# A change to a kernel

A Trainium2 kernel in raw Bass. Each change is traced through the code before it is run; then its result is given, and at the end why.

## The inputs

From the reference program:

~~~python
D_MODEL = 1024
BATCH = 1
SEQ = 1024
DEPTH = 1
N_ATTN_HEADS = 8
HEAD_DIM = 64
ATTN_WIDTH = N_ATTN_HEADS * HEAD_DIM
CONV_GROUPS = 8
CONV_WIDTH = 512
CONV_K = 3
D_FF = 4 * D_MODEL
PLE_DIM = 256
Q_BLOCK = 128
EPS = 1e-6
SPLIT_SIZES = (ATTN_WIDTH, ATTN_WIDTH, ATTN_WIDTH, CONV_WIDTH, CONV_WIDTH, CONV_WIDTH, D_MODEL, D_MODEL)
SPLIT_POINTS = tuple(int(v) for v in np.cumsum(SPLIT_SIZES)[:-1])
D_IN = sum(SPLIT_SIZES)
DEPTH_2 = 2
N_MEM = 256
BLOCK_Q = 128
MIX_WIDTH = D_MODEL
MEM_WIDTH = D_MODEL // 4
MAIN_WIDTH = MIX_WIDTH - MEM_WIDTH
MEM_HEADS = 4
MEM_DIM = MEM_WIDTH // MEM_HEADS
MLA_V = 64
MLA_HEADS = MAIN_WIDTH // MLA_V
MLA_NOPE = 64
MLA_ROPE = 32
MLA_QK = MLA_NOPE + MLA_ROPE
Q_LORA = 384
KV_LORA = 256
ROPE_THETA = 10000.0
MAX_POS_OFFSET = 4096
FOX_DIM = 64
FOX_HEADS = MAIN_WIDTH // FOX_DIM
N_A = (DEPTH_2 + 1) // 2
N_B = DEPTH_2 // 2
A_IN = Q_LORA + KV_LORA + MLA_ROPE + MEM_WIDTH + MIX_WIDTH
_drawn_inputs = setup_inputs
def setup_inputs(seed=0):
    out = dict(first_inputs(seed))
    for name, value in second_inputs(seed + 1).items():
        if name != "x":
            out[name + "_2"] = value
    return out
def setup_inputs(seed=0):
    import zlib
    import numpy as np
    out = dict(_drawn_inputs(seed))
    spreads = {}
    factors = {'g_ple': 8.0,
     'norm_pre_2': 5.145,
     'norm_post_2': 7.744,
     'mem_norm_2': 8.0,
     'q_norm_a_2': 8.0,
     'kv_norm_a_2': 8.0}
    for name, (base, spread) in spreads.items():
        noise = np.random.default_rng([zlib.crc32(name.encode()), seed]).standard_normal(out[name].shape)
        drawn = base * np.exp(spread * noise) if base else spread * noise
        out[name] = __import__('jax').numpy.asarray(drawn.astype(out[name].dtype))
    for name, factor in factors.items():
        out[name] = (out[name] * factor).astype(out[name].dtype)
    return out
~~~

## The kernel

This version passes the check below. Parts that the changes do not touch are left out, as marked.

~~~python
from contextlib import ExitStack
import numpy as np
import concourse.bass as bass
from concourse import mybir
F32 = mybir.dt.float32
F32R = mybir.dt.float32r
I32 = mybir.dt.int32
ALU = mybir.AluOpType
ACT = mybir.ActivationFunctionType
AX = mybir.AxisListType
P = 128
S = 1024
D = 1024
KT = D // P
HALF = 512
N_MEM = 256
EPS = 1e-6
SB_PAIRS = 4
# ... lines 19 to 25 left out
SCALE_MLA = 96.0 ** -0.5
# ... lines 27 to 38 left out
V_QN, V_KVN = 80, 83
# ... lines 40 to 47 left out
TOTAL_SLABS = sum(N_SLABS.values())
class Tally:
    def __init__(self):
        self.counts = {}
    def now(self, what):
        return self.counts.get(what if isinstance(what, str) else id(what), 0)
    def take(self, what, k=1):
        before = self.now(what)
        self.counts[what if isinstance(what, str) else id(what)] = before + k
        return before
    def next(self, what, k=1):
        return self.take(what, k) + k
def program(nc, wall, vecs, consts, xt, pt, memt, pos, spill_x, spill_o, spill_out, spill_gate, out):
    ctx = ExitStack()
    def sb(name, shape, dt):
        return ctx.enter_context(nc.sbuf_tensor(name, shape, dt))
    def sem(name):
        return ctx.enter_context(nc.semaphore(name))
# ... lines 66 to 75 left out
    wh = sb("wh", [P, 2, KT, P], F32R)
    wl = sb("wl", [P, 2, KT, P], F32R)
    with nc.sbuf_tensor("xold_t", [P, KT, S], F32) as xold_t, nc.sbuf_tensor("z_t", [P, KT, S], F32) as z_t:
        pass
    with ExitStack() as second:
        qa2_h, qa2_l, ka2_h, ka2_l = (second.enter_context(nc.sbuf_tensor(n, [P, S], F32R))
# ... lines 82 to 86 left out
    hh = sb("hh", [P, KT, S], F32R)
    hl = sb("hl", [P, KT, S], F32R)
# ... lines 89 to 92 left out
    def at(unit, name, shape, dt, extra=0):
        with ExitStack() as s:
            if unit or extra:
                s.enter_context(nc.sbuf_tensor(name + "_below", [P, unit * UNIT // 4 + extra // 4], F32))
            t = s.enter_context(nc.sbuf_tensor(name, shape, dt))
        return t
# ... lines 99 to 129 left out
    row_sb = at(26, "row_sb", [P, S], F32)
    fr, ff = at(24, "fr", [P, S], F32), at(25, "ff", [P, S], F32)
    p_t = at(16, "p_t", [P, 2, S], F32)
    p_h, p_l = at(20, "p_h", [P, 2, S], F32R), at(16, "p_l", [P, 2, S], F32R)
    pp = [at(u, f"pp{u}", [P, S], F32)[:, :] for u in (18, 19, 22, 23)] + [y_t[:, k, :] for k in range(4)]
    pg = [at(u, f"pg{u}", [P, S], F32) for u in (20, 12)]
# ... lines 136 to 141 stand in the diff
    km_l = [at(18 + 2 * i, f"km_l{i}", [P, 2, N_MEM], F32R, 2048) for i in range(2)]
    vm_h = [at(19 + 2 * i, f"vm_h{i}", [P, 2, 2 * P], F32R) for i in range(2)]
    vm_l = [at(19 + 2 * i, f"vm_l{i}", [P, 2, 2 * P], F32R, 2048) for i in range(2)]
    prob = [[at(16, "prob00", [P, S], F32), at(17, "prob01", [P, S], F32)],
            [at(22, "prob10", [P, S], F32), at(23, "prob11", [P, S], F32)]]
    pt_h = [at(24 + i, f"pt_h{i}", [P, HALF], F32R) for i in range(2)]
# ... lines 148 to 150 left out
    cq_t, ckv_t = at(3, "cq_t", [P, 3, S], F32), at(6, "ckv_t", [P, 2, S], F32)
    cq_h, cq_l = at(0, "cq_h", [P, 3, S], F32R), at(8, "cq_l", [P, 3, S], F32R)
    ckv_h, ckv_l = at(11, "ckv_h", [P, 2, S], F32R), at(13, "ckv_l", [P, 2, S], F32R)
    qa_h, qa_l = at(3, "qa_h", [P, S], F32R), at(4, "qa_l", [P, S], F32R)
    ka_h, ka_l = at(5, "ka_h", [P, S], F32R), at(6, "ka_l", [P, S], F32R)
# ... lines 156 to 162 left out
    trig = at(18, "trig", [P, S], F32)
    qf = at(19, "qf", [P, S], F32)
# ... lines 165 to 176 left out
    gt, gt_late = ([at(u + i, f"gt{u + i}", [P, S], F32) for i in range(2)] for u in (1, 16))
    go = [at(22 + i, f"go{i}", [P, S], F32) for i in range(4)]
    ps = ctx.enter_context(nc.psum_tensor("ps", [P, 2, S], F32))
# ... lines 180 to 182 left out
    init_in, p_in, m_in, pos_in, xold_in = map(sem, ("init_in", "p_in", "m_in", "pos_in", "xold_in"))
    x_in = [sem(f"x_in{k}") for k in range(KT)]
    raw_in, out_in = [sem(f"raw_in{i}") for i in range(2)], [sem(f"out_in{i}") for i in range(4)]
    ot_out, spill_done, end_out = map(sem, ("ot_out", "spill_done", "end_out"))
    w_high, w_split, slab_begun, work_done = map(sem, ("w_high", "w_split", "slab_begun", "work_done"))
    work_free = [sem(f"work_free{i}") for i in range(2)]
    act_end, dve_end, act_chain, dve_chain = map(sem, ("act_end", "dve_end", "act_chain", "dve_chain"))
    const_ready = sem("const_ready")
    high_ready, tile_ready, tile_split = map(sem, ("high_ready", "tile_ready", "tile_split"))
    sq_ready, sq_used, rt_ready, rs_ready = map(sem, ("sq_ready", "sq_used", "rt_ready", "rs_ready"))
    msq_ready, macc_ready, mstat_done = map(sem, ("msq_ready", "macc_ready", "mstat_done"))
    nt_ready, nh_ready, norm_ready = map(sem, ("nt_ready", "nh_ready", "norm_ready"))
    upd_ready, final_ready = map(sem, ("upd_ready", "final_ready"))
    ln_ready, sp_ready, sph_ready, spl_ready = map(sem, ("ln_ready", "sp_ready", "sph_ready", "spl_ready"))
    tri_done, d_ready, pwh_ready, pwl_ready = map(sem, ("tri_done", "d_ready", "pwh_ready", "pwl_ready"))
    av_done, oh_ready, o_ready = map(sem, ("av_done", "oh_ready", "o_ready"))
    abs_ready, ea_ready, pw_ready, rest_done = map(sem, ("abs_ready", "ea_ready", "pw_ready", "rest_done"))
    z_done, z_free, piece_done, piece_free = map(sem, ("z_done", "z_free", "piece_done", "piece_free"))
    op_left, o_in = map(sem, ("op_left", "o_in"))
# ... lines 202 to 207 stand in the diff
    ls_ready, inv_ready, ot_made = map(sem, ("ls_ready", "inv_ready", "ot_made"))
    q_done, kv_done, vt_done = map(sem, ("q_done", "kv_done", "vt_done"))
    qh_ready, ql_ready, kvf_ready, kh_ready, kl_ready, vh_ready, vl_ready = \
        map(sem, ("qh_ready", "ql_ready", "kvf_ready", "kh_ready", "kl_ready", "vh_ready", "vl_ready"))
    fox_ready, fpiece_done, fpiece_free = map(sem, ("fox_ready", "fpiece_done", "fpiece_free"))
    fq_ready, fk_ready, fbias_ready, fqx_ready, fkx_ready, fvh_ready, fvl_ready = \
        map(sem, ("fq_ready", "fk_ready", "fbias_ready", "fqx_ready", "fkx_ready", "fvh_ready", "fvl_ready"))
    gate_out, gate_in = [sem(f"gate_out{i}") for i in range(2)], sem("gate_in")
    silu_ready = sem("silu_ready")
    block = ctx.enter_context(nc.Block())
    def barrier(eng, t, me):
        eng.drain().then_inc(me, 1)
        n = t.next("end")
        eng.wait_ge(act_end, n)
        eng.wait_ge(dve_end, n)
    SB_UNITS = []
# ... lines 224 to 256 left out
    HEAD_TILES = [(c, kb, max(kb * P - c * HALF, 0)) for c in range(2) for kb in range(4 * c + 4)]
# ... lines 258 to 265 left out
    FOX_PARTS = {a + i: (piece, *ks) for a, piece in ((0, "v"), (9, "q"), (16, "k"))
# ... lines 267 to 305 left out
    def _(pool):
        def split(s, slab_words):
            loaded, begun, high = slab_words
            pool.wait_ge(raw_in[s], loaded)
            if begun is not None:
                pool.wait_ge(slab_begun, begun)
            pool.tensor_tensor(wh[:, s, :, :], raw[:, s, :, :], ones.unsqueeze(1).broadcast_to([P, KT, P]), ALU.mult).then_inc(w_high, 1)
            pool.wait_ge(w_high, high)
            pool.tensor_tensor(wl[:, s, :, :], raw[:, s, :, :], wh[:, s, :, :].bitcast(F32), ALU.subtract).then_inc(w_split, 1)
# ... lines 315 to 319 left out
        if TOTAL_SLABS % 2:
            last = TOTAL_SLABS - 1
            split(0, (8 * last + 16, last, last + 1))
    @block.tensor
    def _(pe):
        t = Tally()
        def work():
            w = t.take("work")
            if w >= 2:
                pe.wait_ge(work_free[w % 2], w // 2)
            return w, w % 2
        def evacuated(w):
            pe.wait_ge(work_free[w % 2], w // 2 + 1)
        def slab():
            s = t.take("slab")
            pe.wait_ge(w_split, s + 1)
            t.fresh = True
            return s % 2
        def proj(w, sl, ks, rh, rl, n=S, ready=None, read=None):
            halves = [(a, min(a + HALF, n)) for a in range(0, n, HALF)]
            for i, k in enumerate(ks):
                if ready:
                    ready(i)
                for j, (lw, r) in enumerate(((wh, rh), (wh, rl), (wl, rh))):
                    for a, b in halves:
                        m = pe.matmul(ps[:, w, a:b], lw[:, sl, k, :], r[:, i, a:b],
                                      start=(i == 0 and j == 0), stop=(i == len(ks) - 1 and j == 2))
                        if t.fresh:
                            m.then_inc(slab_begun, 1)
                            t.fresh = False
                if read is not None and k != ks[-1]:
                    m.then_inc(read, 1)
            m.then_inc(work_done, 1)
        def product(ks, rh, rl, n=S, ready=None, sl=None, read=None):
            sl = slab() if sl is None else sl
# ... lines 355 to 389 stand in the diff
                m = pe.transpose(ps[:, slot, j * P:(j + 1) * P], src[:, j * P:(j + 1) * P], ident)
                if j == 0 and slab_next:
                    m.then_inc(slab_begun, 1)
            m.then_inc(work_done, 1)
            return w
        def clear_sums(bank):
            pe.matmul(ob[:, bank, 0:8], zero_r[:, :].bitcast(F32), ones[:, 0:8], start=True, stop=True, skip_group_check=True)
        def column_sums(src, n, bank):
            for j in range(n // P):
                m = pe.matmul(ob[:, bank, j:j + 1], src[:, j * P:(j + 1) * P], ones[:, 0:1],
                              start=False, stop=True, skip_group_check=True)
            return m
        def square_sums(k, ktiles, n, bank=0):
            pe.wait_ge(sq_ready, t.next(sq_ready))
            if k == 0:
                clear_sums(bank)
            column_sums(sq[t.take("sq") % 2], n, bank).then_inc(sq_used, 1)
        def tile_sums(ktiles, n, bank=0):
# ... lines 408 to 410 left out
            if ktiles > 2:
                pe.wait_ge(sq_used, first + ktiles - 1)
                column_sums(acc if ktiles == KT else cq_acc, n, bank)
            for i in range(first + max(ktiles - 1, 0) if ktiles > 2 else first, first + ktiles):
                pe.wait_ge(sq_ready, i + 1)
                column_sums(sq[i % 2], n, bank).then_inc(sq_used, 1)
        def sums_so_far(ktiles, late, bank=0):
# ... lines 418 to 420 left out
            pe.wait_ge(sq_used, t.sq_first + ktiles - late)
            column_sums(acc, S, bank)
        def late_sum(k, bank=0):
            pe.wait_ge(sq_ready, t.sq_first + k + 1)
            column_sums(sq[(t.sq_first + k) % 2], S, bank).then_inc(sq_used, 1)
        def with_late_sums(wait_tile, bank=0):
            def ready(k):
                if k == KT - 2:
                    sums_so_far(KT, 2, bank)
                elif k == KT - 1:
                    late_sum(KT - 2, bank)
                    late_sum(KT - 1, bank)
                wait_tile(k)
            return ready
        def norm_row(n, slab_next=False):
            pe.wait_ge(rs_ready, t.next(rs_ready))
            for j in range(n // P):
                m = pe.transpose(row[:, j * P:(j + 1) * P], rs[:, j:j + 1].broadcast_to([P, P]), ident)
                if j == 0 and slab_next:
                    m.then_inc(slab_begun, 1)
            m.then_inc(row_done, 1)
# ... lines 442 to 448 left out
        def norm_tiles(ktiles):
            base = t.take(norm_ready, ktiles)
            return lambda i: pe.wait_ge(norm_ready, base + i + 1)
# ... lines 452 to 454 left out
        ready = norm_tiles(KT)
# ... lines 456 to 483 left out
        def logits(u):
            pair, chunk, kb, first, n = SB_UNITS[u]
# ... lines 486 to 507 left out
        def av(u):
            pair, chunk, kb, first, n = SB_UNITS[u]
# ... lines 510 to 523 left out
        two_products(hh, hl, ready, begun=False)
# ... lines 525 to 551 left out
        for m in range(KT):
            product(range(KT), hh, hl)
            product(range(KT), hh, hl)
            sl = slab()
            product(range(4), o_h, o_l, sl=sl, ready=(lambda i: pe.wait_ge(o_in, 32)) if m == 0 else None)
# ... lines 557 to 562 left out
        ready = from_split(KT)
        with_sums(lambda m: product(range(KT), hh, hl, ready=ready if m == 0 else None))
        norm_row(S, slab_next=True)
        split_ready = norm_tiles(KT)
        def ready(k):
            square_sums(k, KT, S)
            split_ready(k)
        nch = FF // FF_CHUNK
        for c in range(nch + 1):
# ... lines 572 to 577 left out
            if c > 0:
                b = t.take(tile_split, 2)
                for q in range(2):
                    sl = slab()
                    for m in range(4):
                        product([2 * m, 2 * m + 1], f_h[(c - 1) % 2], f_l[(c - 1) % 2], sl=sl,
                                ready=(lambda i: pe.wait_ge(tile_split, b + i + 1)) if q == m == 0 else None)
        ready = from_split(2)
        for m in range(KT):
            if m % 4 == 0:
                sl = slab()
            product([2 * (m % 4), 2 * (m % 4) + 1], p_h, p_l, sl=sl, ready=ready)
            ready = None
            if m == 0:
                tile_sums(KT, S)
# ... lines 593 to 599 stand in the diff
            if m == 2:
                pe.wait_ge(macc_ready, 1)
                clear_sums(1)
                column_sums(m_acc, N_MEM, 1).then_inc(mstat_done, 1)
        mready, ready = norm_tiles(KT), norm_tiles(KT)
        product(range(KT), hh, hl, ready=with_late_sums(ready))
        product(range(KT), hh, hl, ready=lambda i: norm_row(S) if i == 1 else None)
        for layer in range(2):
# ... lines 608 to 615 stand in the diff
                keys = keys_of(c)
                w, slot = work()
                q0 = c * 256 + qi * P
                q, k = q_of(h), k_of(h)
                parts = [(q[0], k[0], rows), (q[0], k[1], rows), (q[1], k[0], rows)]
                parts = [(l[0:rows, q0:q0 + P], r, n_rows) for l, r, n_rows in parts]
                if bias:
                    if qi == 0:
                        pe.wait_ge(ahead_ready, t.next(ahead_ready))
                    parts.append((bias[0][:, q0:q0 + P], bias[1], P))
                for a, b in widths(keys):
                    masked = causal and b == keys
                    for j, (l, r, n_rows) in enumerate(parts):
# ... lines 629 to 633 left out
                m.then_inc(work_done, 1)
            def turn(n, j):
                if j == 0:
                    pe.wait_ge(pn_ready, t.next(pn_ready, 2))
# ... lines 638 to 640 left out
                for kbl in range(2):
                    for qi in range(2):
                        kb = 2 * j + kbl
# ... lines 644 to 647 left out
            def values(n, g, j):
# ... lines 649 to 654 left out
                last = j == keys_of(c) // 256 - 1
                for kbl in range(2):
                    kb = 2 * j + kbl
# ... lines 658 to 680 left out
        def memory_attention(layer, ready):
            if layer:
                two_products(hh, hl, ready)
            attend(4, MEMORY[layer], lambda piece, group: product(range(KT), hh, hl),
                   lambda h: [q[:, h % 2, :] for q in pads[h // 2]], lambda h: (km_h[layer][:, h // 2, :], km_l[layer][:, h // 2, :]),
                   lambda h, kb: (vm_h[layer][:, kb, h * 64:h * 64 + 64], vm_l[layer][:, kb, h * 64:h * 64 + 64]),
                   P, lambda c: N_MEM, False)
        def gates():
            for m in range(KT):
                product(range(KT), hh, hl)
        def output(two):
            ready = from_split(KT)
            if two:
                pe.matmul(aux[:, 0, 0:8], zero_r[:, :].bitcast(F32), ones[:, 0:8], start=True, stop=True,
                          skip_group_check=True).then_inc(slab_begun, 1)
                two_products(y_h, y_l, ready)
            for m in range(2 if two else 0, KT):
                product(range(KT), y_h, y_l, ready=ready if m == 0 else None)
            tile_sums(KT, S)
# ... lines 700 to 714 stand in the diff
        neg_q = neg_r[:, 0, 0:P]
        def latent_product(sl, ks, first, last, rh, rl, at_k):
            for k in ks:
                for j, (lw, r) in enumerate(((wh, rh), (wh, rl), (wl, rh))):
                    for a in (0, HALF):
                        m = pe.matmul(ps[:, 1, a:a + HALF], lw[:, sl, k, :], r[:, k - at_k, a:a + HALF],
                                      start=(k == first and j == 0), stop=(k == last and j == 2))
                        if t.fresh:
                            m.then_inc(slab_begun, 1)
                            t.fresh = False
# ... lines 725 to 735 left out
        def latent_kv(h):
# ... lines 737 to 741 left out
            latent_product(state["slab"], [3, 4], 3, 4, ckv_h, ckv_l, 3).then_inc(kv_done, 1)
# ... lines 743 to 747 left out
        def softmax(heads, max_operands, max_ready, parts, parts_ready, value_operands, value_ready, dgs):
# ... lines 749 to 761 left out
            def scores(u):
                h, i = divmod(u, N_HT)
                c, kb, n0 = HEAD_TILES[i]
# ... lines 765 to 779 left out
            def values(u):
                h, i = divmod(u, N_HT)
                c, kb, n0 = HEAD_TILES[i]
                g, last = 2 * h + c, kb == 4 * c + 3
# ... lines 784 to 829 left out
        norm_stats(KT, S, slab_next=True)
        ready = norm_tiles(KT)
# ... lines 832 to 864 left out
        maximum, scores, values = softmax(
            heads, lambda h: (fqb[h % 2], fkb[h % 2]), fox_max_ready,
            lambda h: [(fkb[h % 2], fqb[h % 2]), (fkx[h % 2], fqx[h % 2])], fox_parts_ready,
            lambda h, kb: (fv1[h % 2][:, kb, :], fvl[:, h % 2, kb, :]), lambda h: pe.wait_ge(fvl_ready, h + 1), fdg)
        for piece in ("q", "k", "v", "vt"):
            fox_part(piece, 0, KT, 0)
        for step in range(-FOX_AHEAD, heads * N_HT + AV_LAG):
# ... lines 872 to 877 left out
            part, pair = fox_step(step, FOX_PARTS)
# ... lines 879 to 887 left out
    LO, HI = slice(0, 64), slice(64, P)
    @block.scalar
    def _(act):
        t = Tally()
        def work():
            w = t.take("work")
            act.wait_ge(work_done, w + 1)
            return w, w % 2
        def skip(n=1):
            t.take("work", n)
        def evacuated(w):
            act.wait_ge(work_free[w % 2], w // 2 + 1)
        def chain(ins):
            ins.then_inc(act_chain, 1)
            act.wait_ge(act_chain, t.next(act_chain))
        def copy(out_, in_, scale=1.0):
            return act.activation(out_, in_, ACT.Copy, scale=scale)
        def take_out(dst, func=ACT.Copy, n=S, **kw):
            w, slot = work()
            act.activation(dst, ps[:, slot, 0:n], func, **kw).then_inc(work_free[slot], 1)
            return w
        def square(src, n=S):
            i = t.take(sq_used)
# ... lines 911 to 918 stand in the diff
                if ready:
                    ready(k)
                square(src[:, k, :], n)
            roots(n, d)
        def take_out_with_square(dst):
            w, slot = work()
            square(ps[:, slot, :])
            copy(dst, ps[:, slot, :]).then_inc(work_free[slot], 1)
        def norm_tiles(ktiles, n, dst, between=None, tmp=nt):
            for k in range(ktiles):
                act.wait_ge(nt_ready, t.next(nt_ready))
                copy(dst[:, k, :], tmp[k % 2][:, 0:n]).then_inc(nh_ready, 1)
                if between:
                    between(k)
# ... lines 933 to 935 left out
        def q_pair(q):
            w, slot = work()
            copy(q[LO, 0, :], ps[LO, slot, :], SCALE_64)
            copy(q[HI, 1, :], ps[HI, slot, :], SCALE_64).then_inc(high_ready, 1)
# ... lines 940 to 943 left out
        def sb_take(piece, pair, slot, free):
            if piece == "q":
                q = pads[pair % 2][0]
                copy(q[LO, 0, :], ps[LO, slot, :], SCALE_64)
                copy(q[HI, 1, :], ps[HI, slot, :], SCALE_64).then_inc(high_ready, 1)
            elif piece == "k":
                copy(ks[pair % 2][0][:, :], ps[:, slot, :]).then_inc(high_ready, 1)
            elif piece == "v":
                copy(vts[pair % 2][:, :], ps[:, slot, :]).then_inc(free, 1)
            else:
                copy(vs[pair % 2][0][:, :, :], ps[:, slot, :].rearrange("p (k f) -> p k f", k=8)).then_inc(high_ready, 1)
# ... lines 955 to 1007 left out
        for part in range(2):
# ... lines 1009 to 1037 left out
        for c in range(nch + 1):
# ... lines 1039 to 1049 left out
            elif c == nch:
                act.wait_ge(work_done, t.now("work"))
                act.dma_start(p_t[:, :, :], pt.rearrange("(k p) s -> p k s", p=P)).then_inc(p_in, 16)
                for m in range(KT):
# ... lines 1054 to 1056 left out
                    if m == 2:
                        act.wait_ge(p_in, 16)
                        for k in range(2):
                            copy(p_h[:, k, :], p_t[:, k, :]).then_inc(high_ready, 1)
# ... lines 1061 to 1063 left out
        for k, projected in enumerate(((1, 2), (3, 4), (5,), (6,), (7,), (), (), ())):
# ... lines 1065 to 1068 left out
            act.activation(hh[:, k, :], x_t[:, k, :], ACT.Identity, scale=vcol(V_PLE + k)).then_inc(nh_ready, 1)
# ... lines 1070 to 1075 left out
        def a_high(k):
            if k < KT - 1:
                act.wait_ge(gate_tile, k + 1)
            act.activation(hh[:, k, :], x_t[:, k, :], ACT.Identity, scale=vcol(V_PRE2 + k)).then_inc(nh_ready, 1)
# ... lines 1080 to 1102 left out
        square(x_t[:, KT - 1, :])
        spilled = [0]
        def spill():
            act.dma_start(spill_x, x_t[:, :, :]).then_inc(spill_done, 16)
            spilled[0] += 16
        spill()
        roots(S, D)
        def q_high(i):
            w = t.take("work")
            evacuated(w)
# ... lines 1113 to 1128 stand in the diff
                g = t.take("pt")
                act.wait_ge(pt_done, g + 1)
                copy(pt_h[g % 2][:, :], aux[:, g % 2, :]).then_inc(pth_ready, 1)
            for now, before, piece, following in attention_steps(heads, pieces):
                groups = keys_of(before % 4) // 256 if before is not None else 0
                for i in range(2):
                    if i < groups:
                        turned()
                    if now is not None:
                        keys = keys_of(now % 4)
                        w = t.take("work")
                        j = (2 * now + i) % 4
                        act.wait_ge(nm_ready, t.next(nm_ready))
                        act.activation(prob[now % 2][i][:, 0:keys], ps[:, w % 2, 0:keys], ACT.Exp, bias=nm[:, j:j + 1],
# ... lines 1143 to 1147 left out
                if before is not None:
                    h, c = divmod(before, 4)
                    rows = (LO, HI)[h % 2]
                    o = t.take("oa")
                    act.wait_ge(oa_done, o + 1)
                    if c == 0 and h % 2 == 0:
                        if t.now(ot_out) > 0:
                            act.wait_ge(ot_out, t.now(ot_out))
                    copy(ot[rows, c * 256:(c + 1) * 256], ob[0:64, o % 2, 0:256]).then_inc(oa_taken, 1)
                    if c == 3 and h % 2 == 1:
                        act.wait_ge(oa_taken, t.now("oa"))
                        act.dma_start(spill_out[tile_of(h // 2)], ot[:, :]).then_inc(ot_out, 16)
# ... lines 1160 to 1170 left out
        def gate_to_dram(m, tiles=gt):
            i = t.take("gates")
            w = t.take("work")
            evacuated(w)
            act.dma_start(spill_gate[m], tiles[i % 2][:, :]).then_inc(gate_out[i % 2], 16)
        def gates_from_dram():
            for i in range(2):
                act.wait_ge(gate_out[i], 8 * t.now("gates"))
            act.dma_start(gate_t[:, :, :], spill_gate.rearrange("k p s -> p k s")).then_inc(gate_in, 16)
        def gates_and_output(gates_here):
            barrier(act, t, act_end)
            act.wait_ge(ot_out, t.now(ot_out))
# ... lines 1183 to 1187 left out
            def residual():
                act.wait_ge(spill_done, spilled[0])
                act.dma_start(xold_t[:, :, :], spill_x).then_inc(xold_in, 16)
            if gates_here:
                for m in range(KT):
                    if m > 0:
                        act.wait_ge(tile_ready, base + m)
                    last = take_out(gt_late[m % 2][:, :], ACT.Silu)
                    if m > 0:
                        copy(y_h[:, m - 1, :], gt_late[(m - 1) % 2][:, :]).then_inc(high_ready, 1)
# ... lines 1198 to 1200 left out
                copy(y_h[:, KT - 1, :], gt_late[(KT - 1) % 2][:, :]).then_inc(high_ready, 1)
                act.wait_ge(work_done, last + 1)
                residual()
            else:
                residual()
                act.wait_ge(gate_in, 16)
                for m in range(KT + 1):
                    if m < KT:
                        act.activation(gate_t[:, m, :], gate_t[:, m, :], ACT.Silu).then_inc(silu_ready, 1)
                    if m > 0:
                        act.wait_ge(tile_ready, base + m)
                        if m + 3 < KT:
                            fetch(m + 3)
                        copy(y_h[:, m - 1, :], gate_t[:, m - 1, :]).then_inc(high_ready, 1)
            for m in range(KT):
                take_out_with_square(z_t[:, m, :])
# ... lines 1217 to 1244 stand in the diff
            act.wait_ge(q_done, h + 1)
            if h > 0:
                act.wait_ge(ql_ready, h)
            copy(qf[LO, :], ps[LO, 1, :], SCALE_MLA).then_inc(qn_ready, 1)
        def latent_q_high(h):
            act.wait_ge(qn_ready, h + 1)
            act.wait_ge(rope_ready, h + 1)
            copy(qa[h % 2][0][:, :], qf[:, :]).then_inc(qh_ready, 1)
# ... lines 1253 to 1264 left out
        def softmax(heads, lead, dgs, sums):
# ... lines 1266 to 1288 left out
            def log_sum(u):
# ... lines 1290 to 1293 left out
                act.activation(dst, ob[HI, g % 2, :], ACT.Ln).then_inc(ls_ready, 1)
# ... lines 1295 to 1298 left out
            def tile(step):
                done = step - AV_LAG - 1
                if 0 <= step < heads * N_HT:
                    exponential(step)
                if last_of_chunk(done, heads):
                    log_sum(done)
                if 0 <= step < heads * N_HT:
                    high_part(step)
                mh, mi = maximum_of(step, lead, heads) if step >= -lead else (None, None)
                if mh is not None:
                    diagonal(mh, mi)
                if last_of_chunk(done, heads):
                    inverse_sum(done)
# ... lines 1312 to 1329 left out
        ready = updated()
# ... lines 1331 to 1336 left out
        w, slot = work()
# ... lines 1338 to 1360 left out
        def fox_high(what, h):
            pair, rows = h // 2, (LO, HI)[h % 2]
# ... lines 1363 to 1390 left out
    def _(dve):
        t = Tally()
        def work():
            w = t.take("work")
            dve.wait_ge(work_done, w + 1)
            return w, w % 2
        def skip(n=1):
            t.take("work", n)
        def evacuated(w):
            dve.wait_ge(work_free[w % 2], w // 2 + 1)
# ... lines 1401 to 1403 left out
        def chain(ins):
            dve.wait_ge(dve_chain, link(ins))
        def low(dst, src, hi):
            return dve.tensor_tensor(dst, src, hi.bitcast(F32), ALU.subtract)
# ... lines 1408 to 1410 left out
        def norm_row(n, bank=0):
            dve.wait_ge(rt_ready, t.next(rt_ready))
            dve.reciprocal(rs[:, 0:n // P], rt[bank][:, 0:n // P]).then_inc(rs_ready, 1)
            dve.wait_ge(row_done, t.next(row_done))
        def square_adder(ktiles, late=1):
# ... lines 1416 to 1432 left out
        def norm_tiles(src, ktiles, n, gain, hi, lo, between=None, tmp=nt):
            base = t.take(norm_ready, ktiles)
            for k in range(ktiles + 1):
                if k < ktiles:
                    if k >= 2:
                        dve.wait_ge(norm_ready, base + k - 1)
                    dve.scalar_tensor_tensor(out=tmp[k % 2][:, 0:n], in0=src[:, k, :], scalar=vcol(gain + k),
                                                 in1=row[:, 0:n], op0=ALU.mult, op1=ALU.mult).then_inc(nt_ready, 1)
                if k > 0:
                    dve.wait_ge(nh_ready, t.next(nh_ready))
                    low(lo[:, k - 1, :], tmp[(k - 1) % 2][:, 0:n], hi[:, k - 1, :]).then_inc(norm_ready, 1)
                    if between:
                        between(k - 1)
        def norm(src, ktiles, n, gain, hi, lo, bank=0):
            norm_row(n, bank)
            norm_tiles(src, ktiles, n, gain, hi, lo)
        def update(ysrc, xsrc, dst, gain, ready=upd_ready, low_part=None, squares=None):
            norm_row(S)
            before = None
            for k in range(KT + 1):
                if k < KT:
                    now = link(dve.scalar_tensor_tensor(out=ysrc[:, k, :], in0=ysrc[:, k, :], scalar=vcol(gain + k),
# ... lines 1455 to 1502 left out
        for step in range(NU + 4):
            a, m, b = step, step - 1, step - 2
            if 0 <= b < NU:
                pair, chunk, kb, first, n = SB_UNITS[b]
# ... lines 1507 to 1519 left out
            if a < NU:
                pair, chunk, kb, first, n = SB_UNITS[a]
# ... lines 1522 to 1592 left out
        update(y_t, x_t, x_t, V_POST, low_part=low_part)
# ... lines 1594 to 1602 left out
        for c in range(nch + 1):
# ... lines 1604 to 1612 left out
            elif c > 1:
                if c == nch:
                    squares = square_adder(KT)
                for m in range(KT):
# ... lines 1617 to 1620 left out
                    if c == nch and m == 4:
                        for k in range(2):
                            dve.wait_ge(high_ready, t.next(high_ready))
                            low(p_l[:, k, :], p_t[:, k, :], p_h[:, k, :]).then_inc(tile_split, 1)
            if c < nch:
                up_low(c, 1)
        def ple_low(k, gain=V_PLE):
            dve.wait_ge(nh_ready, t.next(nh_ready))
            dve.scalar_tensor_tensor(out=hl[:, k, :], in0=x_t[:, k, :], scalar=vcol(gain + k),
                                     in1=hh[:, k, :].bitcast(F32), op0=ALU.mult, op1=ALU.subtract).then_inc(norm_ready, 1)
        t.take(norm_ready, KT)
        update(y_t, x_t, x_t, V_POSTMLP, low_part=ple_low, squares=square_adder(KT, 2))
# ... lines 1633 to 1636 left out
        def ple_scaled(m):
# ... lines 1638 to 1640 left out
            dve.tensor_tensor(pg[m % 2][:, :], ps[:, slot, :], ple_row[:, :], ALU.mult).then_inc(work_free[slot], 1)
# ... lines 1642 to 1667 left out
        norm_row(S)
        chain(dve.tensor_copy(a_row[:, :], row[:, :]))
        def q_scaled(n):
            w, slot = work()
            for h, rows in ((0, LO), (1, HI)):
                i = dve.scalar_tensor_tensor(out=q_f[n][rows, h, :], in0=ps[rows, slot, :], scalar=SCALE_64,
                                             in1=a_row[rows, :], op0=ALU.mult, op1=ALU.mult)
            i.then_inc(work_free[slot], 1)
            dve.wait_ge(high_ready, t.next(high_ready))
# ... lines 1677 to 1685 stand in the diff
                        ps[:, slot, 0:N_MEM].rearrange("p (k f) -> p k f", k=2), slot)
# ... lines 1687 to 1693 stand in the diff
                w, slot = work()
                i = (2 * n + qi) % 4
                dve.tensor_reduce(nm[:, i:i + 1], ps[:, slot, 0:keys_of(n % 4)], AX.X, ALU.max, negate=True).then_inc(nm_ready, 1)
                return w
            def normed(n, qi, w):
                i = (2 * n + qi) % 4
                evacuated(w)
                chain(dve.reciprocal(rinv[:, i:i + 1], rsum[:, i:i + 1]))
                p = prob[n % 2][qi][:, 0:keys_of(n % 4)]
                dve.tensor_scalar(p, p, rinv[:, i:i + 1], None, ALU.mult).then_inc(pn_ready, 1)
            def turned():
                g = t.take("pt")
                dve.wait_ge(pth_ready, t.next(pth_ready))
                low(pt_l[g % 2][:, :], aux[:, g % 2, :], pt_h[g % 2][:, :]).then_inc(ptl_ready, 1)
            for now, before, piece, following in attention_steps(heads, pieces):
                groups = keys_of(before % 4) // 256 if before is not None else 0
                ws = []
# ... lines 1711 to 1728 left out
        def scaled_out(dst):
            w, slot = work()
            dve.tensor_tensor(dst, ps[:, slot, :], a_row[:, :], ALU.mult).then_inc(work_free[slot], 1)
# ... lines 1732 to 1743 left out
        def gates_and_output(gain, ready, gates_here):
            barrier(dve, t, dve_end)
            n_out = t.take("out_use", KT) // 4
            for m in range(KT):
# ... lines 1748 to 1755 left out
                dve.tensor_tensor(g, g, go[m % 4][:, :], ALU.mult).then_inc(tile_ready, 1)
                dve.wait_ge(high_ready, t.next(high_ready))
                low(y_l[:, m, :], g, y_h[:, m, :]).then_inc(tile_split, 1)
            skip(KT)
            add_squares(KT)
            dve.wait_ge(xold_in, 32 if gain == V_POST2 else 48)
            squares = square_adder(KT) if ready is upd_ready else None
            update(z_t, xold_t, x_t, gain, ready, squares=squares)
        def rope(slot, dst):
            chain(dve.tensor_tensor(dst[64:96, :], ps[64:96, slot, :], trig[64:96, :], ALU.mult))
            chain(dve.tensor_tensor(ps[64:96, slot, :], ps[96:P, slot, :], trig[96:P, :], ALU.mult))
# ... lines 1767 to 1774 stand in the diff
        a0, a1, a2 = (a[HI, :] for a in ang)
        chain(dve.tensor_copy(a0, posi[HI, :]))
        chain(dve.tensor_scalar(a1, a0, ccol(C_INV, HI), None, ALU.mult))
        chain(dve.tensor_scalar(a2, a1, 1.0 / (2 * np.pi), None, ALU.mult))
        chain(dve.tensor_scalar(a2, a2, ccol(C_OFF, HI), None, ALU.add))
        chain(dve.tensor_scalar(a2, a2, 12582912.0, None, ALU.add))
        chain(dve.tensor_scalar(a2, a2, -12582912.0, None, ALU.add))
# ... lines 1782 to 1784 left out
        c3 = float(np.float32(turn - c1 - c2))
        for c in (c1, c2, c3):
            chain(dve.scalar_tensor_tensor(out=a1, in0=a2, scalar=-c, in1=a1, op0=ALU.mult, op1=ALU.add))
        chain(dve.tensor_scalar(a1, a1, ccol(C_SHIFT, HI), None, ALU.add))
        dve.tensor_scalar(a1, a1, 3.1415925, -3.1415925, ALU.min, ALU.max).then_inc(table_ready, 1)
# ... lines 1790 to 1810 stand in the diff
            dve.wait_ge(q_done, h + 1)
            dve.tensor_tensor(qf[HI, :], ps[HI, 1, :], trig[HI, :], ALU.mult).then_inc(rope_ready, 1)
        def latent_q_low(h):
            dve.wait_ge(qh_ready, h + 1)
            low(qa[h % 2][1][:, :], qf[:, :], qa[h % 2][0][:, :]).then_inc(ql_ready, 1)
        def latent_k_low(h):
            dve.wait_ge(kh_ready, h + 1)
            low(ka[h % 2][1][LO, :], kvf[LO, :], ka[h % 2][0][LO, :]).then_inc(kl_ready, 1)
        def latent_v_low(h):
            dve.wait_ge(vh_ready, h + 1)
            low(vl[h % 2][:, :, :], ps[:, 1, :].rearrange("p (k f) -> p k f", k=8)[:, :, 64:P],
                v1[h % 2][:, :, 0:64]).then_inc(vl_ready, 1)
        parts = {2: latent_rope, 4: latent_q_low, 6: latent_k_low, 7: latent_v_low}
        def softmax(heads, lead, sums, sent):
# ... lines 1825 to 1831 left out
            def low_part(u):
# ... lines 1833 to 1836 left out
                low(px_l[u % 4][:, n0:HALF], px[u % 4][:, n0:HALF], px_h[u % 4][:, n0:HALF]).then_inc(pl_ready, 1)
            def tile(step):
                mh, mi = maximum_of(step, lead, heads) if step >= -lead else (None, None)
                if mh is not None:
                    maximum(mh, mi)
                if 0 <= step < heads * N_HT:
                    low_part(step)
            def weighted(step):
# ... lines 1845 to 1849 left out
                g, rows = 2 * h + c, (LO, HI)[h % 2]
                dve.wait_ge(inv_ready, G + g + 1)
                if g % 4 == 0:
                    dve.wait_ge(ot_out, sent + 16 * (g // 4))
                dve.tensor_tensor(ot[rows, c * HALF:(c + 1) * HALF], ob[0:64, g % 2, :], sums[g % 2][rows, :],
                                  ALU.mult).then_inc(ot_made, 1)
# ... lines 1856 to 1875 left out
        chain(dve.scalar_tensor_tensor(out=fe[:, :], in0=fx[:, :], scalar=0.0, in1=fe[:, :], op0=ALU.min, op1=ALU.subtract))
        chain(dve.tensor_tensor_scan(out=fx[:, :], data0=fone[:, :], data1=fe[:, :], initial=0.0, op0=ALU.mult, op1=ALU.add))
# ... lines 1878 to 1881 left out
        chain(dve.scalar_tensor_tensor(out=fq_base[:, :], in0=fe[:, :], scalar=ccol(C_QL), in1=fq_base[:, :],
                                       op0=ALU.mult, op1=ALU.add))
        chain(dve.tensor_scalar(fx[:, :], fsum_f, ccol(C_KH), ccol(C_KONE), ALU.mult, ALU.add))
        for kb, rows in ((fkb[0], HI), (fkb[1], LO)):
# ... lines 1886 to 1892 left out
        def fox_low(what, h):
            pair, rows, other = h // 2, (LO, HI)[h % 2], (HI, LO)[h % 2]
# ... lines 1895 to 1926 left out
    for at, a, b in cols:
        full[:, at:at + b - a] = w[:, a:b]
    return full
def weight_stream(w_in, w_attn_out, w_conv_out, w_o, w_up, w_down, w_ple_gate, w_ple_proj, w_mem_kv,
                  w_out, w_in_a, w_q_up_a, w_kv_up_a, w_in_b):
    slabs = []
# ... lines 1933 to 1952 left out
    for layer in range(2):
# ... lines 1954 to 1973 left out
    for at, g in gains:
# ... lines 1975 to 1983 left out
    before = i[:, None] < i[None, :]
# ... lines 1985 to 2006 left out
def kernel(**inputs):
# ... lines 2008 to 2025 left out
    args = [nc.dram_tensor(n, v.shape, mybir.dt.from_np(v.dtype), kind="ExternalInput").ap() for n, v in arrays.items()]
    args.append(nc.dram_tensor("spill_x", [P, KT, S], F32).ap())
    args.append(nc.dram_tensor("spill_o", [SB_PAIRS, P, 2, S], F32).ap())
    args.append(nc.dram_tensor("spill_out", [KT, P, S], F32).ap())
    args.append(nc.dram_tensor("spill_gate", [KT, P, S], F32).ap())
    args.append(nc.dram_tensor("out_t", [D, S], F32, kind="ExternalOutput").ap())
# ... lines 2032 to 2034 left out
~~~

## The check

Each version is built for the chip and then run in the instruction-level simulator with its race detector on. The run must end, and the outputs must be finite and agree with the reference within bounds. A version can fail by a data race, a semaphore race, a deadlock, NaN or inf, wrong values, a read of memory that it has not written, or a refusal by the build. The simulator fills memory that was never written with NaN and refuses most reads of bytes that still belong to an earlier tile.

## Change 1, to the kernel above

~~~diff
--- before.py
+++ after.py
@@ -136,6 +136,7 @@
     ple_row = at(21, "ple_row", [P, S], F32)
     m_t = at(16, "m_t", [P, KT, N_MEM], F32)
     m_h, m_l = at(16, "m_h", [P, KT, N_MEM], F32R), at(22, "m_l", [P, KT, N_MEM], F32R)
+    mv = [at(1, f"mv{i}", [P, N_MEM], F32, 1024 * i) for i in range(2)]
     mnt = [at(14, f"mnt{i}", [P, N_MEM], F32, 1024 * i) for i in range(2)]
     m_sq, m_acc = at(14, "m_sq", [P, KT, N_MEM], F32), at(13, "m_acc", [P, N_MEM], F32)
     km_h = [at(18 + 2 * i, f"km_h{i}", [P, 2, N_MEM], F32R) for i in range(2)]
@@ -202,6 +203,7 @@
     nm_ready, pn_ready, pt_done = map(sem, ("nm_ready", "pn_ready", "pt_done"))
     pth_ready, ptl_ready, oa_done, oa_taken = map(sem, ("pth_ready", "ptl_ready", "oa_done", "oa_taken"))
     table_ready, sin_ready, qn_ready, rope_ready = map(sem, ("table_ready", "sin_ready", "qn_ready", "rope_ready"))
+    rope_made = sem("rope_made")
     row_done, ple_ready, gate_tile = map(sem, ("row_done", "ple_ready", "gate_tile"))
     mx_done, mx_free, dg_ready = map(sem, ("mx_done", "mx_free", "dg_ready"))
     st_done, ex_ready, ph_ready, pl_ready, at_done = map(sem, ("st_done", "ex_ready", "ph_ready", "pl_ready", "at_done"))
@@ -355,35 +357,36 @@
             w, slot = work()
             proj(slot, sl, ks, rh, rl, n, ready, read)
             return w
-        def memory_values():
-            sl = slab()
-            w, slot = work()
-            for kb in range(2):
-                rows = slice(kb * P, (kb + 1) * P)
-                for k in range(KT):
-                    for j, (l, r) in enumerate(((m_h, wh), (m_l, wh), (m_h, wl))):
-                        m = pe.matmul(ps[:, slot, rows], l[:, k, rows], r[:, sl, k, :],
+        def two_products(rh, rl, ready, begun=True, between=None, lead=0):
+            if not lead:
+                slabs, slots = [slab(), slab()], [work()[1], work()[1]]
+            else:
+                slabs, slots = [slab()], [work()[1]]
+            t.fresh = False
+            def tile(i, k):
+                for j, (lw, r) in enumerate(((wh, rh), (wh, rl), (wl, rh))):
+                    for a in (0, HALF):
+                        m = pe.matmul(ps[:, slots[i], a:a + HALF], lw[:, slabs[i], k, :], r[:, k, a:a + HALF],
                                       start=(k == 0 and j == 0), stop=(k == KT - 1 and j == 2))
-                        if t.fresh:
+                        if j == a == 0 and k == (0, KT - 1)[i] and (i == 1 or not begun):
                             m.then_inc(slab_begun, 1)
-                            t.fresh = False
-            m.then_inc(work_done, 1)
-        def two_products(rh, rl, ready, begun=True, between=None):
-            slabs, slots = [slab(), slab()], [work()[1], work()[1]]
-            t.fresh = False
-            for k in range(KT):
+                if k == KT - 1:
+                    m.then_inc(work_done, 1)
+                    if between and i == 0:
+                        between()
+            for k in range(lead):
+                ready(k)
+                tile(0, k)
+            if lead:
+                slabs.append(slab())
+                slots.append(work()[1])
+                t.fresh = False
+            for k in range(lead):
+                tile(1, k)
+            for k in range(lead, KT):
                 ready(k)
                 for i in range(2):
-                    for j, (lw, r) in enumerate(((wh, rh), (wh, rl), (wl, rh))):
-                        for a in (0, HALF):
-                            m = pe.matmul(ps[:, slots[i], a:a + HALF], lw[:, slabs[i], k, :], r[:, k, a:a + HALF],
-                                          start=(k == 0 and j == 0), stop=(k == KT - 1 and j == 2))
-                            if j == a == 0 and k == (0, KT - 1)[i] and (i == 1 or not begun):
-                                m.then_inc(slab_begun, 1)
-                    if k == KT - 1:
-                        m.then_inc(work_done, 1)
-                        if between and i == 0:
-                            between()
+                    tile(i, k)
         def transposes(src, n, slab_next=False):
             w, slot = work()
             for j in range(n):
@@ -593,7 +596,7 @@
                 ready = lambda i: norm_row(S) if i else None
         pe.matmul(ob[:, 1, 0:8], zero_r[:, :].bitcast(F32), ones[:, 0:8], start=True, stop=True,
                   skip_group_check=True).then_inc(slab_begun, 1)
-        two_products(hh, hl, with_late_sums(norm_tiles(KT)), between=lambda: norm_row(S))
+        two_products(hh, hl, with_late_sums(norm_tiles(KT)), between=lambda: norm_row(S), lead=3)
         for m in range(2, KT):
             product(range(KT), hh, hl, ready=(lambda i: norm_row(N_MEM) if i == 5 else None) if m == 4 else None,
                     read=gate_tile if m == KT - 1 else None)
@@ -608,8 +611,10 @@
             for j in range(2):
                 product(range(KT), m_h, m_l, n=N_MEM, ready=mready)
                 mready = None
+            ws = [product(range(KT), m_h, m_l, n=N_MEM) for j in range(2)]
             for j in range(2):
-                memory_values()
+                evacuated(ws[j])
+                transposes(mv[j], 2)
         def attend(heads, pieces, project, q_of, k_of, v_of, rows, keys_of, causal, bias=None):
             def scores(n, qi):
                 h, c = divmod(n, 4)
@@ -700,15 +705,12 @@
             norm_row(S)
         memory_attention(0, None)
         product(range(KT), hh, hl)
+        product(range(KT), hh, hl)
         tile_sums(3, S, 0)
+        readyq, readykv = norm_tiles(3), norm_tiles(2)
+        product(range(KT), hh, hl, ready=lambda i: norm_row(S) if i == 1 else None)
         tile_sums(2, S, 1)
-        product(range(KT), hh, hl)
-        norm_row(S)
-        readyq = norm_tiles(3)
-        product(range(KT), hh, hl)
-        norm_row(S)
-        readykv = norm_tiles(2)
-        product(range(KT), hh, hl)
+        product(range(KT), hh, hl, ready=lambda i: norm_row(S) if i == 2 else None)
         state = {}
         for w in (t.now("work") - 2, t.now("work") - 1):
             evacuated(w)
@@ -911,8 +913,8 @@
             if i >= 2:
                 act.wait_ge(sq_used, i - 1)
             act.activation(sq[i % 2][:, 0:n], src, ACT.Square).then_inc(sq_ready, 1)
-        def roots(n, d, bank=0):
-            act.wait_ge(sq_used, t.now(sq_used))
+        def roots(n, d, bank=0, late=0):
+            act.wait_ge(sq_used, t.now(sq_used) - late)
             act.activation(rt[bank][:, 0:n // P], ob[:, bank, 0:n // P], ACT.Sqrt, bias=ccol(C_EPS), scale=1.0 / d).then_inc(rt_ready, 1)
         def norm_stats(src, ktiles, n, d, ready=None):
             for k in range(ktiles):
@@ -1113,16 +1115,20 @@
             copy(pads[i][0][LO, 0, :], q_f[i][LO, 0, :])
             copy(pads[i][0][HI, 1, :], q_f[i][HI, 1, :]).then_inc(high_ready, 1)
         def memory_out(i):
-            layer, j = i // 4, i % 2
+            layer, part, j = i // 6, i % 6 // 2, i % 2
+            if part == 1:
+                take_out(mv[j][:, :], n=N_MEM)
+                return
             w, slot = work()
-            if i % 4 < 2:
+            if part == 0:
                 out_ = copy(km_h[layer][:, j, :], ps[:, slot, 0:N_MEM])
             else:
                 out_ = copy(vm_h[layer][:, :, j * P:(j + 1) * P], ps[:, slot, 0:N_MEM].rearrange("p (k f) -> p k f", k=2))
             out_.then_inc(high_ready, 1)
         for i in range(2):
             q_high(i)
-        for i in range(8):
+        act.wait_ge(spill_done, spilled[0])
+        for i in range(12):
             memory_out(i)
         def attend(heads, pieces, project, keys_of, tile_of, ot):
             def turned():
@@ -1217,28 +1223,28 @@
             roots(S, D)
         act.wait_ge(spill_done, spilled[0])
         memory_attention(0)
-        barrier(act, t, act_end)
         act.dma_start(posi[HI, :], pos.partition_broadcast(64)).then_inc(pos_in, 16)
         for k in range(3):
-            if k == 2:
-                gate_to_dram(5, gt_late)
             square(cq_t[:, k, :])
-        roots(S, 384, 0)
-        for k in range(2):
-            square(ckv_t[:, k, :])
-        roots(S, 256, 1)
+        square(ckv_t[:, 0, :])
+        gate_to_dram(5, gt_late)
+        skip()
         act.wait_ge(table_ready, 1)
         act.activation(trig[HI, :], ang[1][HI, :], ACT.Sin).then_inc(sin_ready, 1)
-        skip()
+        roots(S, 384, 0, late=1)
+        square(ckv_t[:, 1, :])
+        act.wait_ge(ot_out, 32)
         norm_tiles(3, S, cq_h)
         gate_to_dram(6, gt_late)
+        roots(S, 256, 1)
         norm_tiles(2, S, ckv_h)
+        act.wait_ge(rope_made, 1)
+        def rope_high(high):
+            copy(high[64:96, :], qf[64:96, :])
+            copy(high[96:P, :], qf[64:96, :]).then_inc(high_ready, 1)
+        rope_high(ka_h)
         gate_to_dram(7, gt_late)
-        barrier(act, t, act_end)
-        for high in (ka_h, ka2_h):
-            copy(high[64:96, :], qf[64:96, :])
-            last = copy(high[96:P, :], qf[64:96, :])
-        last.then_inc(high_ready, 1)
+        rope_high(ka2_h)
         gates_from_dram()
         act.preload_act_table_set("natural_log_exp_and_others")
         def latent_q_nope(h):
@@ -1677,9 +1683,12 @@
             for h, rows in ((0, LO), (1, HI)):
                 low(pads[n][1][rows, h, :], q_f[n][rows, h, :], pads[n][0][rows, h, :])
         def memory_out(i):
-            layer, j = i // 4, i % 2
+            layer, part, j = i // 6, i % 6 // 2, i % 2
+            if part == 1:
+                skip()
+                return
             w, slot = work()
-            if i % 4 < 2:
+            if part == 0:
                 low_out(km_l[layer][:, j, :], km_h[layer][:, j, :], ps[:, slot, 0:N_MEM], slot)
             else:
                 low_out(vm_l[layer][:, :, j * P:(j + 1) * P], vm_h[layer][:, :, j * P:(j + 1) * P],
@@ -1687,7 +1696,7 @@
         for i in range(2):
             zero_pads(pads[i])
             q_scaled(i)
-        for i in range(8):
+        for i in range(12):
             memory_out(i)
         def attend(heads, pieces, project, keys_of):
             def maximum(n, qi):
@@ -1767,8 +1776,6 @@
             return dve.tensor_tensor(dst[64:96, :], ps[64:96, slot, :], dst[64:96, :], ALU.add)
         dve.wait_ge(spill_done, 16)
         memory_attention(0)
-        barrier(dve, t, dve_end)
-        dve.wait_ge(ot_out, 32)
         add_squares(3)
         t.take("sq", 2)
         dve.wait_ge(pos_in, 16)
@@ -1790,21 +1797,21 @@
         gate_scaled(5, gt_late)
         w, slot = work()
         chain(dve.tensor_tensor(ps[HI, slot, :], ps[HI, slot, :], a_row[HI, :], ALU.mult))
-        norm(cq_t, 3, S, V_QN, cq_h, cq_l)
         dve.wait_ge(sin_ready, t.next(sin_ready))
         chain(dve.tensor_scalar(trig[96:P, :], trig[96:P, :], ccol(C_SIGN, slice(96, P)), None, ALU.mult))
         rope(slot, qf).then_inc(work_free[slot], 1)
+        evacuated(w)
+        dve.tensor_scalar(trig[HI, :], trig[HI, :], SCALE_MLA, None, ALU.mult).then_inc(rope_made, 1)
+        norm(cq_t, 3, S, V_QN, cq_h, cq_l)
         gate_scaled(6, gt_late)
         norm(ckv_t, 2, S, V_KVN, ckv_h, ckv_l, 1)
+        def rope_low(high, rest):
+            dve.wait_ge(high_ready, t.next(high_ready))
+            low(rest[64:96, :], qf[64:96, :], high[64:96, :])
+            low(rest[96:P, :], qf[64:96, :], high[64:96, :])
+        rope_low(ka_h, ka_l)
         gate_scaled(7, gt_late)
-        evacuated(w)
-        dve.tensor_scalar(trig[HI, :], trig[HI, :], SCALE_MLA, None, ALU.mult)
-        barrier(dve, t, dve_end)
-        dve.wait_ge(high_ready, t.next(high_ready))
-        for high, rest in ((ka_h, ka_l), (ka2_h, ka2_l)):
-            low(rest[64:96, :], qf[64:96, :], high[64:96, :])
-            last = low(rest[96:P, :], qf[64:96, :], high[64:96, :])
-        chain(last)
+        rope_low(ka2_h, ka2_l)
         for v in v1:
             dve.memset(v[:, :, 64:P].bitcast(F32), 1.0)
         def latent_rope(h):
~~~

### Trace

1. Hunks in order.
   - `mv` is two [P,256] F32 tiles at unit 1, 1 KiB apart.
   - New semaphore `rope_made`.
   - `memory_values` is removed. `two_products` gains `lead` and an inner `tile`; the PLE gate call passes `lead=3`.
   - Memory values become two products, two `evacuated` waits and two transposes per layer.
   - PE tail of layer 0: four products, with statistics and rows regrouped.
   - ACT: `roots` gains `late`; `memory_out` takes 12 works behind a `spill_done` wait. Both barriers after `memory_attention(0)` go, and the rope copies split in two.
   - DVE: matching `memory_out`; both barriers and the `ot_out` wait go; rope moves ahead of `norm(cq_t...)`; `rope_low` runs twice.

2. `two_products` with `lead=3`. First `slabs=[slab()]` and one slot, then tiles k=0,1,2 of product 0. Then the second slab and slot, tiles 0..2 of product 1, then k=3..7 alternating.
   - Each group's k=0, j=0 matmul has `start`, and k=7, j=2 has `stop`. The two groups sit in different `ps` slots, so neither zero region touches the other.
   - `slab_begun`: the zero matmul before the call gives the first increment; with begun=True, product 1 gives one at k=7, j=0, a=0, which follows all of product 0. The total is unchanged.
   - `ready(k)` runs once for each k, 0..7, in order; `with_late_sums` acts only at 6 and 7. `between` still follows product 0's last tile.
   - Can the second `slab()` hang? It needs only the zero matmul's increment, already issued. No.

3. Value layout. A product leaves W^T m, [128 features, 256 keys], in `ps[:, slot, 0:256]`. ACT takes it to `mv[j]`, and `transposes(mv[j], 2)` puts keys kb*128.. by features in columns kb*128... That equals the removed m^T W, and `"p (k f) -> p k f", k=2` reads it unchanged. The transpose is fp32 into PSUM, a legal form.

4. Work counts. PE per layer: 2 K, 2 V, 2 transposes, so 6 works. ACT and DVE use `i // 6` and `i % 6 // 2` over i=0..11; DVE skips part 1, where `take_out` increments `work_free`. Neither engine touches `high_ready` in part 1, so its tally stays paired.
   - Could a mix of ACT and DVE increments on `work_free` meet one wait? Work w starts only after `work_free[w % 2] >= w // 2`, so the increments of a slot come one by one.

5. `mv` ownership. The write precedes the read by `evacuated(ws[j])`: the increment is on the activation that writes `mv`. Layer 1 rewrites `mv[0]` at i=8, after ACT waited for the layer 0 transposes' `work_done` at i=4,5. The earlier tenant of unit 1 is apparently `x_t` (its placement is left out); the spill DMA is covered by the new `spill_done` wait, and readers of `x_t` making hh/hl precede the products ACT has waited on. `gt` at units 1 and 2 is filled during attention, after the transposes.

6. Does ACT square `cq_t` before DVE wrote it, now that the barrier is gone? ACT's last attention step waits `oa_done`; PE's value matmuls need `ptl_ready`, which DVE gives after its `scaled_out` pieces, VectorE being a FIFO per the Trainium skill's PSUM page. So it is ordered, provided no piece comes after the last `turned`; the lines of `attention_steps` are left out.

7. Square counts, base b. ACT squares b..b+2 (cq) and b+3 (ckv 0).
   - Square b+3 waits `sq_used >= b+2`, which `add_squares(3)` apparently supplies (its body is left out). PE then waits b+2 and its own column sum makes b+3.
   - `roots(..., late=1)` has now=b+4 and waits b+3: exactly the cq sums. Square b+4 waits b+3, so its `sq` slot is free.
   - `tile_sums(2,S,1)` makes b+4 and b+5; the second `roots` waits b+5. Bank 0 is read by ACT while PE clears bank 1 at most, so there is no bank collision.

8. Cycle hunt.
   - PE: gate 5, rope product, sums, gate 6 with `norm_row` at i=1. Gate 6's slot needs `gate_scaled(5)`, done early.
   - DVE then needs the rope product and `sin_ready`. ACT's Sin needs `table_ready`, which DVE sends before; gate 5's `evacuated` is met.
   - DVE `norm(cq_t)` needs `rt_ready`, sent after b+3. PE's row answers. ACT converts three tiles. Gate 6 completes, then bank 1 sums, roots and the gate 7 product with a row at i=2. Its slot was freed by `rope(...)`.
   - Every wait has an earlier producer, so no cycle appears.

9. Row and `rs`. The second `norm_row` on DVE follows its cq tile reads, and PE's second row waits for that `rs_ready`. `readyq` takes 3 and `readykv` 2, DVE's order.

10. Rope data. The sum into `qf` increments `work_free`; `evacuated(w)` waits for it, then the scaling of `trig` increments `rope_made`. So ACT's wait covers `qf`, and DVE's later `trig` reads are covered through `rope_made` -> ACT -> `high_ready`. The scaling follows all uses of the unscaled table.
   - `ka_h` is unit 5, the third tile of `cq_t`; `ka_l` is unit 6, the first of `ckv_t`. Both norms have read them: ACT's `norm_tiles` waited `nt_ready`, and DVE's writes follow its own reads.
   - `ka2_h` seems to share bytes with `hh`, still read by the gate 7 product. ACT writes it after `gate_to_dram(7)`, whose `evacuated(w)` waits for that product; DVE writes `ka2_l` after `gate_scaled(7)`. That closes it.
   - `high_ready` has two increments and two waits. The dropped `chain(last)` is replaced for PE by the later DVE increment `kl_ready`.

11. The removed barriers come in equal number from both engines, so `t.next("end")` agrees later. `v1` memsets follow `rope_low(ka2_h...)`, thus also the end of the gate 7 product.

12. The lost DVE wait `ot_out >= 32`. ACT now waits before `norm_tiles(3, S, cq_h)`, so `cq_h` (units 0 to 2) and, through `nh_ready`, `cq_l` (8 to 10) are safe. DVE's earlier writes include `cq_acc`, `ang`, `gt_late` (16, 17), `trig` (18), `qf` (19) and `nt`. The addresses of `ot`, `ang`, `cq_acc` and `nt` are left out, so an overlap cannot be shown; the wait's place just before `cq_h` suggests `ot` lies there.

13. Weighing: no printed line fails. The riskiest access is ACT's unbarriered square of `cq_t`, closed by `act.wait_ge(oa_done, o + 1)`; next is `ot` against the early DVE writes, which would be a data race. A pass is forecast, with a race as the residue.

Verdict before the run: it passes the check (chance of passing: 75 in 100).

### Result

The version failed with a data race.

~~~text
RaceCondition: Single-core race (core 0)
WRITE(qf) without proper synchronization with prior op READ(qf) which is DVE instruction #927, but this WRITE is only synchronized with DVE instructions through #925.
Prior Instruction I-23110 : DVE TensorTensor out=[dt.float32r@ka2_l_set+98304:[[1024, 32], [1, 1024]]] in=[dt.float32@qf_set+65536:[[1024, 32], [1, 1024]], dt.float32@ka2_h_set+65536:[[1024, 32], [1, 1024]]] op=AluOpType.subtract 
Current Instruction I-23114 : DVE TensorTensor wait:S[q_done]>=1 out=[dt.float32@qf_set+65536:[[1024, 64], [1, 1024]]] in=[dt.float32@ps_set+132096:[[2048, 64], [1, 1024]], dt.float32@trig_set+65536:[[1024, 64], [1, 1024]]] op=AluOpType.mult  update:S[rope_ready]++1
~~~

## Trying a fix

The current instruction, I-23114, is the DVE multiply in `latent_rope` that waits for `q_done` and writes `qf[HI, :]`, partitions 64 to 127. The prior one, I-23110, is DVE instruction #927: its output starts at partition 96 of `ka2_l` and it reads `qf[64:96, :]`, so it is the second `low` of `rope_low(ka2_h, ka2_l)`. DVE knows its own completions only through #925. The change deleted `chain(last)`, the wait after these reads; step 10 replaced it only for PE, but it also protected DVE's own rewrite of `qf`. Queue order is no completion wait. A repair must wait for #927 before the rewrite. Chaining the final call does so, and also covers the earlier reads of `rope_low(ka_h, ka_l)`, which precede it on the same engine.

~~~diff
--- before.py
+++ after.py
@@ -1809,8 +1809,8 @@
             dve.wait_ge(high_ready, t.next(high_ready))
             low(rest[64:96, :], qf[64:96, :], high[64:96, :])
-            low(rest[96:P, :], qf[64:96, :], high[64:96, :])
+            return low(rest[96:P, :], qf[64:96, :], high[64:96, :])
         rope_low(ka_h, ka_l)
         gate_scaled(7, gt_late)
-        rope_low(ka2_h, ka2_l)
+        chain(rope_low(ka2_h, ka2_l))
         for v in v1:
             dve.memset(v[:, :, 64:P].bitcast(F32), 1.0)
~~~

The last `low` now increments `dve_chain`, and DVE waits for it before the `v1` memsets and before `latent_rope`, so the read of `qf` is complete when `qf[HI, :]` is rewritten. `chain` takes its count through `link`, as elsewhere, and that `low` carries no other increment. The wait has its producer directly before it, so it adds no cycle. The residue is a later fault, from the removed barriers, that this race stopped the run from reaching. Chance of passing: 88 in 100.

The patched version passed the check.

The pass confirms that the missing completion wait was the fault and that no later race was hidden behind it; the patched version was not run on a chip. The patch cures the fault with one real wait and keeps the split rope copies and the removed barriers. That `link` increments `dve_chain` rests on a left-out body, though `chain` waits on its count.

## Why change 1 failed

For the checker, a DVE write needs a completion wait or an explicit drain after DVE's own earlier read of the same bytes; the message reports the pair for lack of it. Before the change, `chain(last)` was that wait. On silicon, by the held-instruction model of the Trainium skill's VectorE page, the first `v1` memset starts only when the read has finished, since its output starts in quadrant 0 after one in quadrant 3. Harm on a chip is therefore not expected.

The trace in hindsight. Step 11 visited the spot and passed over it: it noted only that the `v1` memsets follow `rope_low(ka2_h...)`. Step 10 dealt with the deleted wait in one sentence: "The dropped `chain(last)` is replaced for PE by the later DVE increment `kl_ready`." That considered only readers of what those instructions write, and left out what they read. Step 10 also asked about `qf` only as written by rope and read by ACT, never who overwrites it next. Its reason for `ka_l`, "DVE's writes follow its own reads", counts program order alone as cover; what covers that overwrite is the chain from `nt_ready` through ACT to `high_ready`.

Step 12's possible second fault, `ot` against early DVE writes, does not stand as shown: the patched version still lacks that DVE wait and passed. Step 13 ranked that pair second, after ACT's square of `cq_t`; neither is the pair in the message. Its "no printed line fails" was false, because the printed `qf` read and rewrite have no wait between them that covers the read.

To carry over. When a change deletes a wait on an engine's own completion, such as `chain(last)`, list the operands that the instruction reads as well as writes. Then find the next instruction on that engine that overwrites any of them, or that reads what was written, and the wait that covers it.
